# A change to a kernel

A Trainium2 kernel in raw Bass. Each change is traced through the code before it is run; then its result is given, and at the end why.

## The inputs

From the reference program:

~~~python
D_MODEL = 1024
BATCH = 1
SEQ = 1024
DEPTH = 1
GRID_W = 64
CTX_LEN = 256
HEAD_DIM = 64
A_HEADS = 8
A_KV_HEADS = 2
A_WINDOW = 128
A_BLOCK = 128
B_HEADS = 8
NA_MAX_KH = 8
NA_KW = 16
NA_ROW_BLOCK = 2
A_WIDTH = A_HEADS * HEAD_DIM
A_KV_WIDTH = A_KV_HEADS * HEAD_DIM
B_WIDTH = B_HEADS * HEAD_DIM
MIX_WIDTH = A_WIDTH + B_WIDTH
IN_COLS = A_WIDTH + 2 * A_KV_WIDTH + 3 * B_WIDTH
FFN_HIDDEN = -(-8 * D_MODEL // (3 * 256)) * 256
N_MOD = 6
ROPE_BASE = 10000.0
EPS = 1e-6
CHUNK = 64
N_MIXERS = 4
GLA_HEADS = 4
GLA_DK = (D_MODEL // 2) // GLA_HEADS
GLA_DV = D_MODEL // GLA_HEADS
GLA_GATE_RANK = 16
GLA_TAU = 16.0
GLA_IN = 2 * GLA_HEADS * GLA_DK + 2 * GLA_HEADS * GLA_DV + GLA_GATE_RANK
POOL_WINDOWS = (2, 4, 8, 16)
POOL_GROUPS = len(POOL_WINDOWS)
POOL_GW = D_MODEL // POOL_GROUPS
SSD_DINNER = 2 * D_MODEL
SSD_HEADDIM = 64
SSD_HEADS = SSD_DINNER // SSD_HEADDIM
SSD_GROUPS = 4
SSD_HPG = SSD_HEADS // SSD_GROUPS
SSD_STATE = 128
SSD_CONV = 4
SB_HEADS = 16
def setup_inputs(seed=0):
    out = dict(first_inputs(seed))
    for name, value in second_inputs(seed + 1).items():
        if name != "x":
            out[name + "_2"] = value
    return out
def setup_inputs(seed=0):
    import zlib
    import numpy as np
    out = dict(_drawn_inputs(seed))
    spreads = {}
    factors = {'norm1_g': 3.813,
     'qn_a': 8.0,
     'kn_a': 8.0,
     'sink_a': 8.0,
     'qn_b': 8.0,
     'kn_b': 8.0,
     'rpb_b': 8.0,
     'on_a': 3.027,
     'on_b': 3.03,
     'ffn_norm_w_2': 4.519,
     'final_norm_w_2': 2.851,
     'gla_norm_w_2': 5.305,
     'ffn_conv_b_2': 4.504}
    for name, (base, spread) in spreads.items():
        noise = np.random.default_rng([zlib.crc32(name.encode()), seed]).standard_normal(out[name].shape)
        drawn = base * np.exp(spread * noise) if base else spread * noise
        out[name] = __import__('jax').numpy.asarray(drawn.astype(out[name].dtype))
    for name, factor in factors.items():
        out[name] = (out[name] * factor).astype(out[name].dtype)
    return out
~~~

## The kernel

This version passes the check below. Parts that the changes do not touch are left out, as marked.

~~~python
from contextlib import ExitStack
import numpy as np
import concourse.bass as bass
from concourse import mybir
F = mybir.dt.float32
R = mybir.dt.float32r
BF = mybir.dt.bfloat16
ALU = mybir.AluOpType
ACT = mybir.ActivationFunctionType
AX = mybir.AxisListType.X
KB = 1024
BIG = 1.0e30
C_ID, C_ONE, C_BLK, C_PERM, C_SUF, C_DV, C_ML, C_MR = [128 * i for i in range(8)]
C_IND = 1024
C_EPS = 1026
C_N = 1032
V_BMOD, V_N1, V_QA, V_KA, V_QB, V_KB, V_ONA, V_ONB = 0, 48, 56, 57, 58, 59, 60, 64
V_N2, V_MIX, V_FFN, V_FIN, V_GLN, V_CW, V_CB = 68, 76, 84, 92, 100, 108, 240
V_N = 288
M_MOD, M_CMOD, M_G1, M_GC, M_QA, M_QB, M_G2, M_RAW = 0, 48, 64, 72, 80, 81, 82, 96
M_N = 144
DNG = [5, 5, 4, 4, 4]
NPM = 6
NH = 22
# ... lines 25 to 28 left out
    def ffn(gu, dn):
        out, h = [], 0
        order = ffn_order()
        for kind, a in order:
            if kind == "gu":
                out += [(gu + "g", a), (gu + "u", a)]
            else:
                out += [(dn, a * 8 + m) for m in range(8)]
        return out
# ... lines 38 to 43 left out
def ffn_order():
    order, done, start = [], 0, 0
    for g, n in enumerate(DNG):
        while done < min(start + n + 1, NH):
            order.append(("gu", done))
            done += 1
        order.append(("dn", g))
        start += n
    return order
def sqrt_table():
    return lambda e: e.preload_act_table_set("sqrt_and_others")
def activation(*a, **k):
    return lambda e: e.activation(*a, **k)
def matmul(*a, **k):
    return lambda e: e.matmul(*a, **k)
def memset(*a, **k):
    return lambda e: e.memset(*a, **k)
def reciprocal(*a, **k):
    return lambda e: e.reciprocal(*a, **k)
def scalar_tensor_tensor(*a, **k):
    return lambda e: e.scalar_tensor_tensor(*a, **k)
def tensor_copy(*a, **k):
    return lambda e: e.tensor_copy(*a, **k)
def tensor_reduce(*a, **k):
    return lambda e: e.tensor_reduce(*a, **k)
def tensor_scalar(*a, **k):
    return lambda e: e.tensor_scalar(*a, **k)
def tensor_tensor(*a, **k):
    return lambda e: e.tensor_tensor(*a, **k)
def tensor_tensor_reduce(*a, **k):
    return lambda e: e.tensor_tensor_reduce(*a, **k)
def transpose(*a, **k):
    return lambda e: e.transpose(*a, **k)
def build(nc, T, out):
    B0 = 16512
    names = {}
    def at(name, off, shape, dt):
        return nc.alloc_sbuf_tensor_at(name, shape, dt, offset=off)
    o = B0
    cst = at("cst", o, [128, C_N], F); o += C_N * 4
    vec = at("vec", o, [128, V_N], F); o += V_N * 4
    mv = at("mv", o, [128, M_N], F); o += M_N * 4
    idb = at("idb", o, [128, 128], BF); o += 256
    mlb = at("mlb", o, [128, 128], BF); o += 256
    mrb = at("mrb", o, [128, 128], BF); o += 256
    snk = at("snk", o, [128, 16], F); o += 64
    csl = at("csl", o, [128, 16], F); o += 64
    nmx = at("nmx", o, [128, 32], F); o += 128
    den = at("den", o, [128, 32], F); o += 128
    rdn = at("rdn", o, [128, 32], F); o += 128
    oss = at("oss", o, [128, 16], F); o += 64
    ors = at("ors", o, [128, 16], F); o += 64
    ege = at("ege", o, [128, 4, 16], F); o += 256
    dsn = at("dsn", o, [128, 32], F); o += 128
    o = (o + 31) // 32 * 32
    A_RAW, A_W = o, o + 12 * KB
# ... lines 100 to 102 left out
    AH = o
    hh = at("hh", o, [128, 8, 1024], R); o += 32 * KB
    hl = at("hl", o, [128, 8, 1024], R); o += 32 * KB
    U = o
    with ExitStack() as ctx:
        sem = lambda n: ctx.enter_context(nc.semaphore(n))
        S = [ctx.enter_context(nc.psum_tensor(f"S{i}", [128, 1024], F)) for i in range(3)]
        M = [ctx.enter_context(nc.psum_tensor(f"M{i}", [128, 512], F)) for i in range(2)]
        class Queue:
            def __init__(self, name):
                self.name, self.sem, self.n, self.items, self.seen = name, sem("s_" + name), 0, [], {}
            def wait(self, *toks):
                for s, v in toks:
                    if self.seen.get(s.name, 0) < v:
                        self.seen[s.name] = v
                        self.items.append(lambda e, s=s, v=v: e.wait_ge(s, v))
            def run(self, f, *toks):
                self.wait(*toks)
                self.items.append(f)
            def op(self, f, *toks):
                self.wait(*toks)
                self.n += 1
                self.items.append(lambda e: f(e).then_inc(self.sem, 1))
                return (self.sem, self.n)
        pe, act, dve, pool, sp = (Queue(n) for n in ("pe", "act", "dve", "pool", "sp"))
        def load(s, n, dst, src, *toks):
            sp.run(lambda e: e.dma_start(dst, src).then_inc(s, 16), *toks)
            return (s, 16 * n)
        class Ring:
            def __init__(self, n):
                self.n, self.i, self.readers, self.held = n, 0, [()] * n, None
            def take(self):
                if self.i % self.n == self.held:
                    self.i += 1
                k = self.i % self.n
                self.i += 1
                return k, self.readers[k]
        slots = Ring(3)
        mslot = Ring(2)
# ... lines 142 to 147 left out
        def src_of(kind, m):
            if kind == "mod":
                return T["w_mod0"][m], 1024
            if kind in ("d1", "d2"):
                g = m // 8
                k0, k = sum(DNG[:g]), DNG[g]
                return T["w_" + kind][m % 8][:, 128 * k0:128 * (k0 + k)], 128 * k
            return T["w_" + kind][m], 1024
        def load_slab():
            i = cur["load"]
            if i >= (len(plan) if raw_gate else NPM + 18):
                return
            cur["load"] += 1
            src, n = src_of(*plan[i])
            j = i % 3
            loaded[i] = load(s_raw[j], i // 3 + 1, raw[:, j, 0:n], src, *(raw_free[i - 3] if i >= 3 else ()), *raw_gate)
# ... lines 164 to 182 left out
        def split_ahead():
            while cur["split"] < min(at_slab["done"] + 2, at_slab["hold"]):
                split_slab()
        def next_slab(kind):
            i = at_slab["i"]
            at_slab["i"] += 1
            assert plan[i][0] == kind, (plan[i], kind)
            return split[i]
        def slab_done(w_i, tok):
            w_free[w_i] = (tok,)
            at_slab["done"] += 1
            split_ahead()
        class Product:
            def __init__(self, kind, kt, mm, hi, lo, toks, ctx_act=None):
                self.k_, self.w_i, wt = next_slab(kind)
                self.kt, self.mm, self.hi, self.lo, self.toks, self.cx = kt, mm, hi, lo, toks, ctx_act
                self.j, free = slots.take()
                pe.wait(*wt, *free)
                if ctx_act is not None:
                    self.jc, cfree = mslot.take()
                    pe.wait(*cfree)
            def step(self, k, count=False):
                kt, mm, j = self.kt, self.mm, self.j
                pe.wait(*self.toks[k])
                wk, vk = wh[:, self.k_, k, 0:mm], wl[:, self.k_, k, 0:mm]
                for n, (w, x) in enumerate(((wk, self.hi), (wk, self.lo), (vk, self.hi))):
# ... lines 209 to 220 left out
                return (pe.sem, pe.n)
        def gemm(kind, kt, mm, hi, lo, toks, fill=(), done=None, ctx_act=None):
            p = Product(kind, kt, mm, hi, lo, toks, ctx_act)
            fill = list(fill)
            for k in range(kt):
                t = p.step(k, done is not None)
                if done is not None:
                    done.append(t)
                if fill:
                    f = fill.pop(0)
                    if f is not None:
                        f()
            return (p.j, p.tok) if ctx_act is None else (p.j, p.jc, p.tok)
        def gemm_pair(kinds, mms, hi, lo, toks, ctx_act=None, fill=()):
            a = Product(kinds[0], 8, mms[0], hi, lo, toks, ctx_act)
            b = Product(kinds[1], 8, mms[1], hi, lo, toks, ctx_act)
# ... lines 237 to 247 left out
            return (a.j, a.tok), (b.j, b.tok)
        def all_of(toks):
            return tuple(x for t in toks for x in t)
        s_c = sem("s_c")
# ... lines 252 to 254 left out
        ID = cst[:, C_ID:C_ID + 128]
        EPS = cst[:, C_EPS:C_EPS + 1]
        hch = at("hch", U, [128, 8, 256], R)
        hcl = at("hcl", U + 8 * KB, [128, 8, 256], R)
        P_QB, P_KA, P_KB, P_V = U, U + 16 * KB, U + 21 * KB, U + 41 * KB
        P_QA, P_CS = U + 66 * KB, U + 82 * KB
        P_SQ, P_RS, P_RP, P_VT = U + 90 * KB, U + 95 * KB, U + 100 * KB, U + 100 * KB
# ... lines 262 to 279 left out
        def mt_load(n):
            t_mt[n] = load(s_mt[n % 4], n // 4 + 1, mtl[:, n % 4, :], T["w_modT"][n], *mt_done.get(n - 4, ()))
# ... lines 282 to 294 left out
        t_msk = act.op(activation(mrb[:, :], cst[:, C_MR:C_MR + 128], ACT.Copy))
# ... lines 296 to 299 left out
        def mt_sum(n):
            for i in range(2):
                c = (M_RAW, M_CMOD)[i] + NPM + n
                t = dve.op(tensor_tensor_reduce(mjk[:, :], mtl[:, n % 4, :], crow[:, i, :], 1.0, 0.0,
                           ALU.mult, ALU.add, mv[:, c:c + 1]), t_mt[n], t_crs, (dve.sem, dve.n))
            mt_done[n] = (t,)
# ... lines 306 to 327 left out
        slots.readers[j] = mslot.readers[jc] = (t,)
# ... lines 329 to 348 left out
        def xr(k, eng):
            t_xr[k] = eng.op(tensor_tensor(xw[:, k, :], xw[:, k, :], rs[:, :], ALU.mult), t_rs, t_xw[k])
# ... lines 351 to 367 left out
        mslot.readers[jm] = (t1, t2)
# ... lines 369 to 418 left out
        def stage1(u):
# ... lines 420 to 446 left out
            w = 1280 if cx else 1024
            t = act.op(activation(sq[:, 0:w], dst[:, 0:w], ACT.Square), st[u], *free_sq[0])
            pe.wait(t)
            blk = cst[:, C_BLK:C_BLK + 128]
            pe.run(matmul(S[j][:, 0:512], blk, sq[:, 0:512], start=True, stop=True))
            f = matmul(S[j][:, 512:1024], blk, sq[:, 512:1024], start=True, stop=True)
            if cx:
                pe.run(f)
                t = pe.op(matmul(M[jc][:, 0:256], blk, sq[:, 1024:1280], start=True, stop=True))
            else:
                t = pe.op(f)
            free_sq[0] = (t,)
            w = 1280 if cx else 1024
            tt = act.op(activation(rs[:, 0:1024], S[j][:, :], ACT.Ln, bias=EPS), t, *st.get("rs_free", ()))
            slots.readers[j] = (tt,)
            if cx:
                tt = act.op(activation(rs[:, 1024:1280], M[jc][:, 0:256], ACT.Ln, bias=EPS))
                mslot.readers[jc] = (tt,)
            tt = act.op(activation(rs[:, 0:w], rs[:, 0:w], ACT.Exp, scale=-0.5), tt)
            tt = dve.op(scalar_tensor_tensor(dst[:, 0:w], dst[:, 0:w], g, rs[:, 0:w], ALU.mult, ALU.mult), tt, t_qg, st[u])
            st["rs_free"] = (tt,)
            st[u, "n"] = tt
            t_ready[u] = (tt,)
        def stage2(u):
            kind, dst, g, rope = units[u]
            if not rope:
                return
            j, free = slots.take()
            pe.wait(st[u, "n"], *free)
            pm = cst[:, C_PERM:C_PERM + 128]
            pe.run(matmul(S[j][:, 0:512], pm, dst[:, 0:512], start=True, stop=True))
            t = pe.op(matmul(S[j][:, 512:1024], pm, dst[:, 512:1024], start=True, stop=True))
            ta = dve.op(tensor_tensor(rp[:, :], S[j][:, :], cs[:, 1, :], ALU.mult), t, t_cs, *free_rp[0], *free_vt[0])
            slots.readers[j] = (ta,)
            tb = pool.op(tensor_tensor(dst[:, 0:1024], dst[:, 0:1024], cs[:, 0, :], ALU.mult), t, t_cs, st[u, "n"])
            tb = pool.op(tensor_tensor(dst[:, 0:1024], dst[:, 0:1024], rp[:, :], ALU.add), ta, tb)
            free_rp[0] = (tb,)
            t_ready[u] = (tb,)
        nu = len(units)
        for s in range(nu):
            fill = [None] * 8
            if s >= 3:
                fill[0] = lambda: stage2(s - 3)
            if s >= 2:
                fill[3] = lambda: stage1(s - 1)
            if s == 2:
                stage1(0)
            stage0(s, fill)
        stage2(nu - 3)
        stage1(nu - 1)
        stage2(nu - 2)
        stage2(nu - 1)
        pp = at("pp", AH, [128, 3, 896], F)
        pth = at("pth", AH + 11 * KB, [128, 2, 7, 128], R)
        ptl = at("ptl", AH + 18 * KB, [128, 2, 7, 128], R)
        qs = at("qs", AH + 25 * KB, [128, 2, 1024], R)
        qx = at("qx", AH + 33 * KB, [128, 1024], R)
        kh = at("kh", AH + 41 * KB, [128, 2, 1280], R)
        kl = at("kl", AH + 51 * KB, [128, 2, 1280], R)
        osq = at("osq", AH + 37 * KB, [128, 512], F)
        ohl = at("ohl", AH + 61 * KB, [128, 2, 4, 64], F)
        vh = at("vh", U + 98 * KB, [128, 2, 10, 128], R)
        bt = at("bt", A_RAW, [128, 2, 1472], F)
        cb = at("cb", A_W, [128, 1024], F)
        mr = at("mr", A_W + 4 * KB, [128, 3, 1024], F)
        oa = at("oa", P_CS, [128, 8, 512], F)
        ob = at("ob", P_QA, [128, 8, 512], F)
        p1 = (st[nu - 1], *st["rs_free"], *free_sq[0], *free_vt[0], *free_rp[0])
        t_cb = load(sem("s_cb"), 1, cb[:, :], T["c_row"].to_broadcast([128, 1024]), *p1)
        t_sk = load(sem("s_sk"), 1, snk[:, 0:8], T["sink"].to_broadcast([128, 8]))
        t_cbs = act.op(activation(cb[:, :], cb[:, :], ACT.Silu), t_cb)
        t_snk = act.op(activation(snk[:, 8:16], snk[:, 0:8], ACT.Copy, scale=-1.0), t_sk)
        s_mr = [sem(f"s_mr{i}") for i in range(3)]
        mr_free, t_mods = {}, []
        def mod_load(n):
            if n < 32:
                st["mr", n] = load(s_mr[n % 3], n // 3 + 1, mr[:, n % 3, :], T["w_modT"][16 - NPM + n], *p1,
                                   *mr_free.get(n - 3, ()))
        def mod_col(n):
            r = mr[:, n % 3, :]
            t = pool.op(tensor_tensor(r, r, cb[:, :], ALU.mult), st["mr", n], t_cbs)
            return t
        def mod_sum(n, t):
            r = mr[:, n % 3, :]
            t = act.op(activation(r, r, ACT.Copy, accum_out=mv[:, M_RAW + 16 + n:M_RAW + 17 + n]), t)
            mr_free[n] = (t,)
            t_mods.append(t)
            mod_load(n + 3)
        s_bt = [sem("s_bt0"), sem("s_bt1")]
        bt_free, t_bt = {}, {}
        def bias_table(h):
            t_bt[h] = load(s_bt[h % 2], h // 2 + 1, bt[:, h % 2, :], T["bias"][h], *p1, *bt_free.get(h - 2, ()))
        def bias_neg(h):
            t_bt[h] = act.op(activation(bt[:, h % 2, :], bt[:, h % 2, :], ACT.Copy, scale=-1.0), t_bt[h])
        heads = []
        for p in range(4):
# ... lines 543 to 547 left out
        bcol = [6 * 64, 4 * 64, 896, 896, 896, 896, 2 * 64, 0]
        items = []
        for n, (kind, h, p) in enumerate(heads):
            for b in range(8):
                if kind == "a":
                    b0, b1 = max(b - 1, 0), min(b + 1, 7)
                    items.append((n, kind, h, p, b, 128 * b0, 128 * (b1 - b0 + 1)))
                else:
                    items.append((n, kind, h, p, b, start[b], size[b]))
        srd, ptr, pring, ptring = Ring(2), Ring(2), Ring(3), Ring(2)
        srd.readers = [slots.readers[0], slots.readers[1]]
        banks = [S[2][:, 0:512], S[2][:, 512:1024]]
        ptr.readers = [slots.readers[2], slots.readers[2]]
        o_free = [mslot.readers[0], mslot.readers[1]]
        it = {}
        q_rd, v_rd, t_qk, t_vh = {}, {}, {}, {}
        s_hd = [sem("s_hd0"), sem("s_hd1")]
        n_hd = [0, 0]
        def halves(n):
            return slice(64 * (n % 2), 64 * (n % 2) + 64), slice(64 - 64 * (n % 2), 128 - 64 * (n % 2))
        def prep_head(n):
            kind, h, p = heads[n]
            z = n % 2
            own, other = halves(n)
            src, u = (qa[:, p, :], 10 + p) if p < 4 else (qb[:, p - 4, :], 10 + p)
            free = q_rd.get(z, ())
            first = n < 2
            ta = act.op(activation(qs[own, z, :], src[own, :], ACT.Copy), *t_ready[u], *p1, *free)
            lo = dve if first else pool
            tb = lo.op(tensor_tensor(qx[own, :], src[own, :], qs[own, z, :].bitcast(F), ALU.subtract),
                       ta, *t_ready[u], *p1, *free, (pool.sem, pool.n))
            n_hd[z] += 1
            t = load(s_hd[z], n_hd[z], qs[other, z, :].bitcast(F), qx[own, :].bitcast(F), tb)
            if n < 2 or kind == "b":
                k, u = (ka[:, :], 0) if kind == "a" else (kb[:, p - 4, :], p - 3)
                ta = act.op(activation(kh[own, z, :], k[own, :], ACT.Copy), *t_ready[u], *p1, *free)
                tb = lo.op(tensor_tensor(kl[own, z, :], k[own, :], kh[own, z, :].bitcast(F), ALU.subtract),
                           ta, *t_ready[u], *p1, *free, (pool.sem, pool.n))
                load(s_hd[z], n_hd[z] + 1, kh[other, z, :].bitcast(F), kh[own, z, :].bitcast(F), ta)
                n_hd[z] += 2
                t = load(s_hd[z], n_hd[z], kl[other, z, :].bitcast(F), kl[own, z, :].bitcast(F), tb)
            t_qk[n] = (t, tb)
            if not first:
                pool.wait(tb)
        def keep_warm(n):
            bk, free = ptr.take()
            pe.wait(t_msk, *free)
            for _ in range(n):
                t = pe.op(matmul(banks[bk], idb[:, :], mlb[:, :].unsqueeze(1).to_broadcast([128, 4, 128]), start=True, stop=True))
            ptr.readers[bk] = (t,)
        def prep_v(n):
            z = n % 2
            c = 64 * n if n < 2 else 128 + 64 * (n - 8)
            u = 5 if n < 2 else 6 + (n - 8) // 2
            free = v_rd.get(z, ())
            v = vv[:, :, c:c + 64]
            h_, l_ = vh[:, z, :, 0:64], vh[:, z, :, 64:128]
            ta = act.op(activation(h_, v, ACT.Copy), *t_ready[u], *p1, *free)
            tb = pool.op(tensor_tensor(l_, v, h_.bitcast(F), ALU.subtract), ta, *t_ready[u], *p1, *free)
            t_vh[z, n >= 8] = (ta, tb)
        def qk(i):
            n, kind, h, p, b, k0, L = items[i]
            s_, free = srd.take()
            D = S[s_]
            z = n % 2
            Q = qs[:, z, 128 * b:128 * b + 128]
            pe.wait(*t_qk[n], t_msk, *free)
            w = 256 + L
            parts = [(0, 256, 1024, None)]
            n1 = min(256, L)
            if kind == "a":
                m = (256, mlb) if b > 0 else (384, mrb)
                parts.append((256, 256 + n1, k0, m))
                if L > 256:
                    parts.append((512, w, k0 + 256, (512, mrb)))
            else:
                parts += [(256, 512, k0, None), (512, w, k0 + 256, None)]
            for c0, c1, kc, m in parts:
                for x, K in enumerate((kh, kl)):
# ... lines 627 to 629 left out
                    else:
                        pe.run(f)
                if m is not None:
                    f = matmul(D[:, m[0]:m[0] + 128], idb[:, :], m[1][:, :], start=False, stop=True)
                    if c1 == w:
                        t = pe.op(f)
                    else:
                        pe.run(f)
            q_rd[z] = (t,)
            col = b + 8 * (n % 4)
            nm = nmx[:, col:col + 1]
            old = it.get(("col", col), ())
            if kind == "a":
                t = dve.op(tensor_reduce(nm, D[:, 0:w], AX, ALU.min), t, *old)
                t = dve.op(tensor_scalar(nm, nm, snk[:, 8 + h:9 + h], None, ALU.min), t, t_snk)
            else:
                bc = bcol[b]
                t = dve.op(tensor_reduce(nm, D[:, 0:256], AX, ALU.min), t, *old)
                t = dve.op(tensor_tensor_reduce(D[:, 256:w], D[:, 256:w], bt[:, h % 2, bc:bc + L], 1.0, nm,
                           ALU.add, ALU.min, nm), t, t_bt[h])
                bt_free[h] = (t,)
            it[i] = (s_, w, t, col, old)
        def ex(i):
            s_, w, t, col, old = it[i]
            D, nm = S[s_], nmx[:, col:col + 1]
            pk, pfree = pring.take()
            t = act.op(activation(pp[:, pk, 0:w], D[:, 0:w], ACT.Exp, bias=nm, scale=-1.0,
                       accum_out=den[:, col:col + 1]), t, *pfree, *old)
            srd.readers[s_] = (t,)
            it[i] = (pk, t)
        def tr(i):
            n, kind, h, p, b, k0, L = items[i]
            pk, t = it[i]
            pe.wait(t)
            nt = (256 + L + 127) // 128
            tk, tfree = ptring.take()
            toks = []
            for half in range(2):
                tiles = list(range(4 * half, min(4 * half + 4, nt)))
                if not tiles:
                    continue
                bk, free = ptr.take()
                pe.wait(*free)
                for x in tiles:
                    f = transpose(banks[bk][:, 128 * (x - 4 * half):128 * (x - 4 * half) + 128],
                                  pp[:, pk, 128 * x:128 * x + 128], ID)
                    if x == tiles[-1]:
                        tp = pe.op(f)
                    else:
                        pe.run(f)
                pring.readers[pk] = (tp,)
                src = banks[bk][:, 0:128 * len(tiles)]
                H, Lo = (y[:, tk, 4 * half:4 * half + len(tiles), :].rearrange("p a b -> p (a b)") for y in (pth, ptl))
                ta = act.op(activation(H, src, ACT.Copy), tp, *tfree)
                tb = dve.op(tensor_tensor(Lo, src, H.bitcast(F), ALU.subtract), tp, ta, *tfree)
                toks += [ta, tb]
                ptr.readers[bk] = (ta, tb)
            it[i, "t"] = (tk, toks, nt)
        def av(i):
            n, kind, h, p, b, k0, L = items[i]
            tk, toks, nt = it[i, "t"]
            ok = b // 4
            pe.wait(*toks)
            if b % 4 == 0:
                pe.wait(*o_free[ok], *t_vh[n % 2, kind == "b"])
            tiles = [8, 9] + [k0 // 128 + x for x in range(nt - 2)]
            O = M[ok][:, 128 * (b % 4):128 * (b % 4) + 128]
            for x, v in enumerate(tiles):
                V = vh[:, n % 2, v, :]
                pe.run(matmul(O, pth[:, tk, x, :], V, start=x == 0, stop=False))
                f = matmul(O, ptl[:, tk, x, :], V, start=False, stop=x == nt - 1)
                if x == nt - 1:
                    t = pe.op(f)
                else:
                    pe.run(f)
            ptring.readers[tk] = (t,)
            v_rd[n % 2] = (t,)
            if b % 4 == 3:
                late.append(lambda: normalise(n, kind, h, b, ok, t, it[i][1]))
        late = []
        def normalise(n, kind, h, b, ok, t, te):
            c = 8 * (n % 4) + 4 * ok
            dst = (oa if kind == "a" else ob)[:, 4 * ok:4 * ok + 4, 64 * h:64 * h + 64]
            dc = den[:, c:c + 4]
            if kind == "a":
                te = act.op(activation(dsn[:, c:c + 4], nmx[:, c:c + 4], ACT.Exp, bias=snk[:, h:h + 1]), te, t_sk)
                te = dve.op(tensor_tensor(dc, dc, dsn[:, c:c + 4], ALU.add), te)
            r = dve.op(reciprocal(rdn[:, c:c + 4], dc), te)
            R4 = rdn[:, c:c + 4].unsqueeze(2).to_broadcast([128, 4, 64])
            O4 = M[ok][:, :].rearrange("p (a b) -> p a b", b=128)
            ta = dve.op(tensor_tensor(dst, O4[:, :, 0:64], R4, ALU.mult), t, r, *p1)
            tb = dve.op(tensor_tensor(ohl[:, ok, :, :], O4[:, :, 64:128], R4, ALU.mult), *it.get(("ohl", ok), ()))
            o_free[ok] = (tb,)
            tb = pool.op(tensor_tensor(dst, dst, ohl[:, ok, :, :], ALU.add), ta, tb)
            it["ohl", ok] = (tb,)
            for x in range(4):
                it["col", c + x] = (r,)
            it[kind, "o"] = tb
        def out_square(n, b):
            c = 8 * n + b
            st["osq"] = act.op(activation(osq[:, :], (oa, ob)[n][:, b, :], ACT.Square, accum_out=oss[:, c:c + 1]),
                               it["ab"[n], "o"], *st.get("osq_t", ()), *p1)
            st["osq_t"] = (st["osq"],)
        def out_scale(n, b, eng):
            buf, c = (oa, ob)[n][:, b, :], 8 * n + b
            t_on[n, b] = eng.op(tensor_scalar(buf, buf, ors[:, c:c + 1], None, ALU.mult), st["or", n])
        def out_ln(n):
            o8 = slice(8 * n, 8 * n + 8)
            st["ln", n] = act.op(activation(ors[:, o8], oss[:, o8], ACT.Ln, bias=EPS, scale=1.0 / 512), st["osq"])
        def out_exp(n):
            o8 = slice(8 * n, 8 * n + 8)
            st["or", n] = act.op(activation(ors[:, o8], ors[:, o8], ACT.Exp, scale=-0.5), st["ln", n])
        t_on = {}
        t_pz = dve.op(memset(pp[:, :, 832:896], 0.0), *p1)
        pe.wait(t_pz)
        bias_table(0)
        bias_table(1)
        for n in range(3):
            mod_load(n)
        prep_head(0)
        prep_head(1)
        prep_v(0)
        prep_v(1)
        NI = len(items)
        keep_warm(60)
        for i in range(NI + 2):
            if i < NI:
                n, kind, h, p, b = items[i][:5]
                if kind == "b" and b == 0:
                    bias_neg(h)
                qk(i)
                if b == 7 and kind == "b" and h + 2 < 8:
                    bias_table(h + 2)
                if b == 1 and 1 <= n < 15:
                    prep_head(n + 1)
                if b == 4 and 7 <= n < 15:
                    prep_v(n + 1)
            if late:
                late.pop(0)()
            if 1 <= i < 4:
                keep_warm(8)
            if 1 <= i <= NI:
                tr(i - 1)
            if i < NI:
                ex(i)
            if i >= 2:
                av(i - 2)
            if i % 4 == 1 and i < 128:
                t_mc = mod_col(i // 4)
            if i % 4 == 3 and i < 128:
                mod_sum(i // 4, t_mc)
            if 68 <= i < 76:
                out_square(0, i - 68)
            if i == 76:
                out_ln(0)
                out_exp(0)
            if i % 4 == 3 and 79 <= i < 111:
                out_scale(0, (i - 79) // 4, pool)
            if i == NI - 1:
                raw_gate.extend(bt_free[6] + bt_free[7])
                for _ in range(3):
                    load_slab()
            if i == NI:
                for b in range(4):
                    out_square(1, b)
        late.pop(0)()
        for b in range(4, 8):
            out_square(1, b)
        out_ln(1)
        w_gate.extend([t_mods[-1], t_cbs])
        at_slab["hold"] = len(plan)
        split_ahead()
        t = dve.op(tensor_tensor(mv[:, M_MOD + 16:M_MOD + 48], mv[:, M_RAW + 16:M_RAW + 48],
                   vec[:, V_BMOD + 16:V_BMOD + 48], ALU.add), t_mods[-1])
        t_mod = dve.op(scalar_tensor_tensor(mv[:, M_G2:M_G2 + 8], mv[:, M_MOD + 32:M_MOD + 40], 1.0,
                       vec[:, V_N2:V_N2 + 8], ALU.add, ALU.mult), t)
        xt = at("xt", U, [128, 8, 1024], F)
        x2 = at("x2", U + 32 * KB, [128, 1024], F)
        sqt = at("sqt", U + 36 * KB, [128, 2, 1024], F)
        rs2 = at("rs2", U + 44 * KB, [128, 1024], F)
        tt_ = at("tt_", U + 48 * KB, [128, 3, 1024], F)
        s_xt = [sem(f"s_xt{i}") for i in range(8)]
        att_done = (it["b", "o"], (pe.sem, pe.n))
        t_xt = [(load(s_xt[k], 1, xt[:, k, :], T["xT"][k][:, 0:1024], *att_done),) for k in range(8)]
        slots.readers = [srd.readers[0], srd.readers[1], ptr.readers[0] + ptr.readers[1]]
        mslot.readers = [o_free[0], o_free[1]]
        t_h = [()] * 8
        def turn(k):
            n, f_ = k // 4, k % 4
            buf, g = (oa, ob)[n], vec[:, V_ONA + k:V_ONA + k + 1]
            for half in range(2):
                j, free = mslot.take()
                pe.wait(*free)
                for b in range(4):
                    pe.wait(t_on[n, 4 * half + b])
                    f = transpose(M[j][:, 128 * b:128 * b + 128], buf[:, 4 * half + b, 128 * f_:128 * f_ + 128], ID)
                    if b == 3:
                        t = pe.op(f)
                    else:
                        pe.run(f)
                r = slice(512 * half, 512 * half + 512)
                ta = act.op(activation(hh[:, k, r], M[j][:, :], ACT.Copy, scale=g), t, *att_done, st["osq"])
                tb = dve.op(scalar_tensor_tensor(hl[:, k, r], M[j][:, :], g, hh[:, k, r].bitcast(F),
                            ALU.mult, ALU.subtract), ta, *att_done)
                mslot.readers[j] = (ta, tb)
                t_h[k] += (ta, tb)
        turn(0)
        out_exp(1)
        for b in range(8):
            out_scale(1, b, pool if b % 2 else dve)
        turn(1)
        turn(2)
        sqr = Ring(2)
        x2s = {"tok": (), "free": ()}
        def square(k, tok, X):
            a, free = sqr.take()
            if k == 6:
                act.run(sqrt_table())
            t = act.op(activation(sqt[:, a, :], X[:, k, :], ACT.Square), *tok, *free, *x2s.get("ovl", ()))
            if k == 0:
                t = pool.op(tensor_copy(x2[:, :], sqt[:, a, :]), t, *x2s["free"])
            elif k < 7:
                t = pool.op(tensor_tensor(x2[:, :], x2[:, :], sqt[:, a, :], ALU.add), t, *x2s["tok"])
            else:
                x2s["last"] = (a, t)
            sqr.readers[a] = (t,)
            if k < 7:
                x2s["tok"] = (t,)
        def rstd(dst, free_dst=()):
            j, free = slots.take()
            one = cst[:, C_ONE:C_ONE + 128]
            a, t7 = x2s["last"]
            pe.wait(*free, *x2s["tok"])
            for c in (0, 512):
                pe.run(matmul(S[j][:, c:c + 512], one, x2[:, c:c + 512], start=True, stop=False))
            t = [pe.op(matmul(S[j][:, c:c + 512], one, sqt[:, a, c:c + 512], start=False, stop=True), t7)
                 for c in (0, 512)]
            x2s["free"] = sqr.readers[a] = (t[1],)
            for i, c in enumerate((0, 512)):
                r = dst[:, c:c + 512]
                t[i] = act.op(activation(r, S[j][:, c:c + 512], ACT.Sqrt, bias=EPS), t[i], *free_dst)
                slots.readers[j] = (t[i],)
                t[i] = dve.op(reciprocal(r, r), t[i])
            return t[1]
        ttr = Ring(3)
        def normed(G, SH, toks):
            t_rs = rstd(rs2)
            out_, ys = [], {}
            def first(k):
                a, free = ttr.take()
                y = tt_[:, a, :]
                t = dve.op(scalar_tensor_tensor(y, xt[:, k, :], G[:, k:k + 1], rs2[:, :], ALU.mult, ALU.mult),
                           t_rs, *toks[k], *free)
                s = None if SH is None else SH[:, k:k + 1]
                if s is not None and k % 2:
                    t = act.op(activation(y, y, ACT.Identity, bias=s), t)
                if s is None or k % 2:
                    ta = act.op(activation(hh[:, k, :], y, ACT.Copy), t)
                else:
                    ta = act.op(activation(hh[:, k, :], y, ACT.Identity, bias=s), t)
                ys[k] = (a, y, s, ta)
            first(0)
            for k in range(8):
                if k < 7:
                    first(k + 1)
                a, y, s, ta = ys[k]
                h = hh[:, k, :].bitcast(F)
                if s is None or k % 2:
                    tb = (pool if k % 2 else dve).op(tensor_tensor(hl[:, k, :], y, h, ALU.subtract), ta)
                else:
                    tb = dve.op(scalar_tensor_tensor(hl[:, k, :], y, s, h, ALU.add, ALU.subtract), ta)
                ttr.readers[a] = (tb,)
                out_.append((ta, tb))
            return out_
        fin = None
        def residual(k, j, t, gate, sq_last):
            f = (scalar_tensor_tensor(xt[:, k, :], S[j][:, :], gate, xt[:, k, :], ALU.mult, ALU.add)) \
                if gate is not None else (tensor_tensor(xt[:, k, :], S[j][:, :], xt[:, k, :], ALU.add))
            t = dve.op(f, t, t_mod, *t_xt[k])
            slots.readers[j] = (t,)
            t_xt[k] = (t,)
            if sq_last:
                square(k, (t,), xt)
                if fin is not None and k < 7:
                    t_xt[k] = (act.op(activation(xt[:, k, :], xt[:, k, :], ACT.Copy,
                                                 scale=vec[:, V_FIN + k:V_FIN + k + 1]), (act.sem, act.n), t),)
        x2s["ovl"] = att_done
        x2s["free"] = att_done
        pair = gemm_pair(("out", "out"), (128, 128), hh, hl, t_h,
                         fill=[lambda k=k: turn(k) for k in range(3, 8)] + [lambda: None] * 3)
        for m in range(8):
            j, t = pair[m] if m < 2 else gemm("out", 8, 128, hh, hl, t_h)
            residual(m, j, t, mv[:, M_MOD + 16 + m:M_MOD + 17 + m], True)
        fh = at("fh", U + 60 * KB, [128, 6, 1024], R)
        fl = at("fl", U + 84 * KB, [128, 6, 1024], R)
# ... lines 925 to 928 left out
        def emit_hidden(j_, y, ty, r, ring_k):
            q = j_ % 6
            ta = dve.op(tensor_copy(fh[:, q, :], y), ty, *hid_free.get(j_ - 6, ()))
            tb = pool.op(tensor_tensor(fl[:, q, :], y, fh[:, q, :].bitcast(F), ALU.subtract), ty, ta)
            hid[j_] = (ta, tb)
            return tb
        def down(kind, g, gate, final):
            k0, n = sum(DNG[:g]), DNG[g]
            for m in range(8):
# ... lines 938 to 940 left out
                for k in range(n):
                    q = (k0 + k) % 6
                    pe.wait(*hid[k0 + k])
                    for i_, (w, x) in enumerate(((wh, fh), (wh, fl), (wl, fh))):
                        stt, en = k == 0 and i_ == 0, k == n - 1 and i_ == 2
# ... lines 946 to 959 left out
        sgr.readers = prr.readers = None
        sgr.readers, prr.readers = [all_of(t_h)] * 2, [all_of(t_h)] * 2
        x2s["ovl"] = ()
        for kind, a in ffn_order():
# ... lines 964 to 980 left out
        ttr.readers = [prr.readers[0] + prr.readers[1] + sgr.readers[0] + sgr.readers[1]] * 3
# ... lines 982 to 1004 left out
        slots.readers[j] = (t_glr,)
        jg, gfree = mslot.take()
        jd, dfree = slots.take()
        slots.held = jd
        Z, Dm = S[jd][:, 0:512], S[jd][:, 512:1024]
        dec = {"z": dfree, "d": dfree, "g": ffn_done, "gd": []}
        def decay_a(i):
            t = pe.op(matmul(Z, glr[0:17, 128 * i:128 * i + 128], wg2[0:17, :], start=True, stop=True),
                      t_glr, t_w2, *dec["z"])
            g = ge[:, 0, :]
            ta = act.op(activation(g, Z, ACT.Abs), t, *dec["g"])
            ta = act.op(activation(g, g, ACT.Exp, scale=-1.0), ta)
            ta = act.op(activation(g, g, ACT.Ln, bias=1.0), ta)
            tb = dve.op(scalar_tensor_tensor(gz[:, 0, :], Z, 0.0, g, ALU.min, ALU.subtract), ta, t, *dec["g"])
            dec["z"] = dec["t"] = (tb,)
# ... lines 1020 to 1033 left out
        def decay(i):
            return [None, lambda: decay_a(i), None, None, None, None, lambda: decay_b(i)]
# ... lines 1036 to 1074 left out
        kvr.readers = [mslot.readers[0], mslot.readers[1]]
# ... lines 1076 to 1117 left out
        def scan_step(h, c):
            kv(h, c)
            if len(lag) > 2:
                oo()
        def head_squares(h, t):
            for d in range(2):
                ta = act.op(activation(gsq[:, d, :], go_[:, h % 2, d, :], ACT.Square), t, *free_gsq[0])
            st["hs"] = pool.op(tensor_tensor(gsq[:, 0, :], gsq[:, 0, :], gsq[:, 1, :], ALU.add), ta)
        def head_norm(h):
# ... lines 1127 to 1134 left out
            O = vo[:, h, :, :].rearrange("p a b -> p (a b)")
# ... lines 1136 to 1141 left out
        def scan_fill(x):
            if not 0 <= x <= 9:
                return ()
            h, half = x // 2, x % 2
            steps = [lambda c=c: scan_step(h, 8 * half + c) for c in range(8)] if x < 8 else \
                [lambda: (oo() if lag else None)] * 3 + [None] * 5
            if half == 1 and h > 0:
                inner = steps[3]
                steps[3] = lambda: ((inner() if inner else None), head_norm(h - 1))
            return steps
# ... lines 1152 to 1184 left out
        ttr.readers = [all_of(t_h)] * 3
# ... lines 1186 to 1191 left out
        sqr.readers = [x2s["tok"] + x2s["free"]]
        t_z = [dve.op(memset(ub[:, i, 0:2], 0.0), *t, *x2s["tok"]) for i in range(2)]
        ubr = Ring(2)
        ubr.readers = [(t_z[1],), (t_z[1],)]
        tring = {0: all_of(t_h), 1: all_of(t_h)}
        hid_free = {}
        def conv(j, t, buf, which, n):
            a, free = ubr.take()
            x = buf[:, 0, :]
            t0 = act.op(activation(ub[:, a, 2:1026], S[j][:, :], ACT.Copy), t, *free)
            w = [vec[:, V_CW + 44 * i + n:V_CW + 44 * i + n + 1] for i in range(3)]
            t1 = act.op(activation(x, S[j][:, :], ACT.Identity, scale=w[2], bias=vec[:, V_CB + n:V_CB + n + 1]),
                        *tring[which])
            slots.readers[j] = (t1,)
            t2 = dve.op(scalar_tensor_tensor(x, ub[:, a, 1:1025], w[1], x, ALU.mult, ALU.add), t0, t1)
            t3 = dve.op(scalar_tensor_tensor(x, ub[:, a, 0:1024], w[0], x, ALU.mult, ALU.add), t2)
            ubr.readers[a] = (t3,)
            return t3
        fin = []
        for kind, a in ffn_order():
# ... lines 1212 to 1237 left out
        for k, ta in fin:
# ... lines 1239 to 1243 left out
        def _(e):
            for f in pe.items:
                f(e)
        @block.scalar
        def _(e):
            for f in act.items:
                f(e)
        @block.vector
        def _(e):
            for f in dve.items:
                f(e)
        @block.gpsimd
        def _(e):
            for f in pool.items:
                f(e)
        @block.sync
        def _(e):
            for f in sp.items:
                f(e)
# ... lines 1263 to 1286 left out
    dc = np.zeros((128, 23, 64), int)
    ok = np.zeros((128, 23, 64), bool)
# ... lines 1289 to 1304 left out
def cols(v):
    return np.ascontiguousarray(v).reshape(-1, 128).T
def slabs(w):
    k, m = w.shape
    return np.ascontiguousarray(w.reshape(k // 128, 128, m // 128, 128).transpose(2, 1, 0, 3)).reshape(m // 128, 128, k)
def layout(i):
    f = np.float32
    A = {}
    cst, cs = constants()
# ... lines 1314 to 1348 left out
    dr, dc, ok = bias_index()
# ... lines 1350 to 1362 left out
def kernel(**inputs):
# ... lines 1364 to 1367 left out
    T = {}
    for name, a in arrays.items():
        T[name] = nc.dram_tensor(f"in_{name}", a.shape, mybir.dt.from_np(a.dtype), kind="ExternalInput").ap()
    T["spill"] = nc.dram_tensor("spill", (8, 128, 1024), F).ap()
    out = nc.dram_tensor("out_0", (8, 128, 1024), F, kind="ExternalOutput").ap()
# ... lines 1373 to 1377 left out
~~~

## The check

Each version is built for the chip and then run in the instruction-level simulator with its race detector on. The run must end, and the outputs must be finite and agree with the reference within bounds. A version can fail by a data race, a semaphore race, a deadlock, NaN or inf, wrong values, a read of memory that it has not written, or a refusal by the build. The simulator fills memory that was never written with NaN and refuses most reads of bytes that still belong to an earlier tile. The race detector takes semaphore waits and drains, with what follows from them, as order. Queue order serves between TensorE's matmuls and transposes, except in the row-tile case below; on another engine it does not order a compute instruction's write after an earlier compute instruction's read, whatever the distance. It also counts as data races, when nothing orders them, two engines on one PSUM bank and 32-partition quadrant, reads included; two matmuls from different row tiles of one tiling mode into one bank and quadrant; and two Pool instructions in which different Q7 cores both read or both write the same 16 partitions, the cores being counted from each operand's start partition. A wait on an engine's compute instruction covers its earlier compute instructions. Most reads of SBUF or PSUM bytes last written under another tensor's name are refused, padding included.

## Change 1, to the kernel above

~~~diff
--- before.py
+++ after.py
@@ -50,8 +50,8 @@
         order.append(("dn", g))
         start += n
     return order
-def sqrt_table():
-    return lambda e: e.preload_act_table_set("sqrt_and_others")
+def ln_table():
+    return lambda e: e.preload_act_table_set("natural_log")
 def activation(*a, **k):
     return lambda e: e.activation(*a, **k)
 def matmul(*a, **k):
@@ -497,14 +497,14 @@
         stage2(nu - 2)
         stage2(nu - 1)
         pp = at("pp", AH, [128, 3, 896], F)
-        pth = at("pth", AH + 11 * KB, [128, 2, 7, 128], R)
-        ptl = at("ptl", AH + 18 * KB, [128, 2, 7, 128], R)
+        pt = at("pt", AH + 11 * KB, [128, 2, 2, 7, 128], R)
         qs = at("qs", AH + 25 * KB, [128, 2, 1024], R)
         qx = at("qx", AH + 33 * KB, [128, 1024], R)
         kh = at("kh", AH + 41 * KB, [128, 2, 1280], R)
         kl = at("kl", AH + 51 * KB, [128, 2, 1280], R)
         osq = at("osq", AH + 37 * KB, [128, 512], F)
-        ohl = at("ohl", AH + 61 * KB, [128, 2, 4, 64], F)
+        ii = at("ii", AH + 39 * KB, [128, 64], F)
+        ot = at("ot", AH + 61 * KB, [128, 2, 256], F)
         vh = at("vh", U + 98 * KB, [128, 2, 10, 128], R)
         bt = at("bt", A_RAW, [128, 2, 1472], F)
         cb = at("cb", A_W, [128, 1024], F)
@@ -558,7 +558,8 @@
         srd.readers = [slots.readers[0], slots.readers[1]]
         banks = [S[2][:, 0:512], S[2][:, 512:1024]]
         ptr.readers = [slots.readers[2], slots.readers[2]]
-        o_free = [mslot.readers[0], mslot.readers[1]]
+        oring, otr = Ring(2), Ring(2)
+        oring.readers = [mslot.readers[0], mslot.readers[1]]
         it = {}
         q_rd, v_rd, t_qk, t_vh = {}, {}, {}, {}
         s_hd = [sem("s_hd0"), sem("s_hd1")]
@@ -611,7 +612,10 @@
             D = S[s_]
             z = n % 2
             Q = qs[:, z, 128 * b:128 * b + 128]
-            pe.wait(*t_qk[n], t_msk, *free)
+            pe.wait(*free)
+            if i >= 3:
+                join(i - 3, s_)
+            pe.wait(*t_qk[n], t_msk)
             w = 256 + L
             parts = [(0, 256, 1024, None)]
             n1 = min(256, L)
@@ -639,6 +643,7 @@
             col = b + 8 * (n % 4)
             nm = nmx[:, col:col + 1]
             old = it.get(("col", col), ())
+            it[i, "j"] = (take_out(i - 3, s_, t),) if i >= 3 else ()
             if kind == "a":
                 t = dve.op(tensor_reduce(nm, D[:, 0:w], AX, ALU.min), t, *old)
                 t = dve.op(tensor_scalar(nm, nm, snk[:, 8 + h:9 + h], None, ALU.min), t, t_snk)
@@ -655,7 +660,7 @@
             pk, pfree = pring.take()
             t = act.op(activation(pp[:, pk, 0:w], D[:, 0:w], ACT.Exp, bias=nm, scale=-1.0,
                        accum_out=den[:, col:col + 1]), t, *pfree, *old)
-            srd.readers[s_] = (t,)
+            srd.readers[s_] = (t, *it[i, "j"])
             it[i] = (pk, t)
         def tr(i):
             n, kind, h, p, b, k0, L = items[i]
@@ -679,7 +684,7 @@
                         pe.run(f)
                 pring.readers[pk] = (tp,)
                 src = banks[bk][:, 0:128 * len(tiles)]
-                H, Lo = (y[:, tk, 4 * half:4 * half + len(tiles), :].rearrange("p a b -> p (a b)") for y in (pth, ptl))
+                H, Lo = (pt[:, tk, y, 4 * half:4 * half + len(tiles), :].rearrange("p a b -> p (a b)") for y in (0, 1))
                 ta = act.op(activation(H, src, ACT.Copy), tp, *tfree)
                 tb = dve.op(tensor_tensor(Lo, src, H.bitcast(F), ALU.subtract), tp, ta, *tfree)
                 toks += [ta, tb]
@@ -688,43 +693,46 @@
         def av(i):
             n, kind, h, p, b, k0, L = items[i]
             tk, toks, nt = it[i, "t"]
-            ok = b // 4
-            pe.wait(*toks)
-            if b % 4 == 0:
-                pe.wait(*o_free[ok], *t_vh[n % 2, kind == "b"])
+            ok, free = oring.take()
+            pe.wait(*toks, *free, *t_vh[n % 2, kind == "b"])
             tiles = [8, 9] + [k0 // 128 + x for x in range(nt - 2)]
-            O = M[ok][:, 128 * (b % 4):128 * (b % 4) + 128]
             for x, v in enumerate(tiles):
-                V = vh[:, n % 2, v, :]
-                pe.run(matmul(O, pth[:, tk, x, :], V, start=x == 0, stop=False))
-                f = matmul(O, ptl[:, tk, x, :], V, start=False, stop=x == nt - 1)
+                f = matmul(M[ok][:, 0:256], vh[:, n % 2, v, :], pt[:, tk, :, x, :], start=x == 0, stop=x == nt - 1)
                 if x == nt - 1:
                     t = pe.op(f)
                 else:
                     pe.run(f)
             ptring.readers[tk] = (t,)
             v_rd[n % 2] = (t,)
+            o_, ofree = otr.take()
+            t = act.op(activation(ot[:, o_, :], M[ok][:, 0:256], ACT.Copy), t, *ofree, *p1)
+            oring.readers[ok] = (t,)
+            it[i, "o"] = (o_, t)
+        def join(i, s_):
+            o_, t = it[i, "o"]
+            pe.wait(t, t_ii)
+            pe.run(matmul(S[s_][:, 960:1024], ot[:, o_, 0:128], ii[:, :], start=True, stop=False))
+            t = pe.op(matmul(S[s_][:, 960:1024], ot[:, o_, 128:256], ii[:, :], start=False, stop=True))
+            otr.readers[o_] = (t,)
+            return t
+        def take_out(i, s_, t):
+            n, kind, h, p, b, k0, L = items[i]
+            buf = oa if kind == "a" else ob
+            t = dve.op(tensor_copy(buf[:, b, 64 * h:64 * h + 64], S[s_][:, 960:1024]), t, *p1)
             if b % 4 == 3:
-                late.append(lambda: normalise(n, kind, h, b, ok, t, it[i][1]))
-        late = []
-        def normalise(n, kind, h, b, ok, t, te):
-            c = 8 * (n % 4) + 4 * ok
-            dst = (oa if kind == "a" else ob)[:, 4 * ok:4 * ok + 4, 64 * h:64 * h + 64]
-            dc = den[:, c:c + 4]
-            if kind == "a":
-                te = act.op(activation(dsn[:, c:c + 4], nmx[:, c:c + 4], ACT.Exp, bias=snk[:, h:h + 1]), te, t_sk)
-                te = dve.op(tensor_tensor(dc, dc, dsn[:, c:c + 4], ALU.add), te)
-            r = dve.op(reciprocal(rdn[:, c:c + 4], dc), te)
-            R4 = rdn[:, c:c + 4].unsqueeze(2).to_broadcast([128, 4, 64])
-            O4 = M[ok][:, :].rearrange("p (a b) -> p a b", b=128)
-            ta = dve.op(tensor_tensor(dst, O4[:, :, 0:64], R4, ALU.mult), t, r, *p1)
-            tb = dve.op(tensor_tensor(ohl[:, ok, :, :], O4[:, :, 64:128], R4, ALU.mult), *it.get(("ohl", ok), ()))
-            o_free[ok] = (tb,)
-            tb = pool.op(tensor_tensor(dst, dst, ohl[:, ok, :, :], ALU.add), ta, tb)
-            it["ohl", ok] = (tb,)
-            for x in range(4):
-                it["col", c + x] = (r,)
-            it[kind, "o"] = tb
+                c = 8 * (n % 4) + b - 3
+                dst, dc, te = buf[:, b - 3:b + 1, 64 * h:64 * h + 64], den[:, c:c + 4], it[i][1]
+                if kind == "a":
+                    te = act.op(activation(dsn[:, c:c + 4], nmx[:, c:c + 4], ACT.Exp, bias=snk[:, h:h + 1]), te, t_sk)
+                    te = dve.op(tensor_tensor(dc, dc, dsn[:, c:c + 4], ALU.add), te)
+                r = dve.op(reciprocal(rdn[:, c:c + 4], dc), te, *it.get(("rdn", c), ()))
+                R4 = rdn[:, c:c + 4].unsqueeze(2).to_broadcast([128, 4, 64])
+                to = pool.op(tensor_tensor(dst, dst, R4, ALU.mult), t, r)
+                it["rdn", c] = (to,)
+                for x in range(4):
+                    it["col", c + x] = (r,)
+                it[kind, "o"] = to
+            return t
         def out_square(n, b):
             c = 8 * n + b
             st["osq"] = act.op(activation(osq[:, :], (oa, ob)[n][:, b, :], ACT.Square, accum_out=oss[:, c:c + 1]),
@@ -740,6 +748,7 @@
             o8 = slice(8 * n, 8 * n + 8)
             st["or", n] = act.op(activation(ors[:, o8], ors[:, o8], ACT.Exp, scale=-0.5), st["ln", n])
         t_on = {}
+        t_ii = dve.op(tensor_tensor(ii[:, :], cst[:, C_ID:C_ID + 64], cst[:, C_ID + 64:C_ID + 128], ALU.add), *p1)
         t_pz = dve.op(memset(pp[:, :, 832:896], 0.0), *p1)
         pe.wait(t_pz)
         bias_table(0)
@@ -752,7 +761,7 @@
         prep_v(1)
         NI = len(items)
         keep_warm(60)
-        for i in range(NI + 2):
+        for i in range(NI + 3):
             if i < NI:
                 n, kind, h, p, b = items[i][:5]
                 if kind == "b" and b == 0:
@@ -764,15 +773,17 @@
                     prep_head(n + 1)
                 if b == 4 and 7 <= n < 15:
                     prep_v(n + 1)
-            if late:
-                late.pop(0)()
+            if i >= NI:
+                z, free = srd.take()
+                pe.wait(*free)
+                srd.readers[z] = (take_out(i - 3, z, join(i - 3, z)),)
             if 1 <= i < 4:
                 keep_warm(8)
             if 1 <= i <= NI:
                 tr(i - 1)
             if i < NI:
                 ex(i)
-            if i >= 2:
+            if 2 <= i < NI + 2:
                 av(i - 2)
             if i % 4 == 1 and i < 128:
                 t_mc = mod_col(i // 4)
@@ -792,7 +803,6 @@
             if i == NI:
                 for b in range(4):
                     out_square(1, b)
-        late.pop(0)()
         for b in range(4, 8):
             out_square(1, b)
         out_ln(1)
@@ -812,7 +822,7 @@
         att_done = (it["b", "o"], (pe.sem, pe.n))
         t_xt = [(load(s_xt[k], 1, xt[:, k, :], T["xT"][k][:, 0:1024], *att_done),) for k in range(8)]
         slots.readers = [srd.readers[0], srd.readers[1], ptr.readers[0] + ptr.readers[1]]
-        mslot.readers = [o_free[0], o_free[1]]
+        mslot.readers = [oring.readers[0], oring.readers[1]]
         t_h = [()] * 8
         def turn(k):
             n, f_ = k // 4, k % 4
@@ -844,7 +854,7 @@
         def square(k, tok, X):
             a, free = sqr.take()
             if k == 6:
-                act.run(sqrt_table())
+                act.run(ln_table())
             t = act.op(activation(sqt[:, a, :], X[:, k, :], ACT.Square), *tok, *free, *x2s.get("ovl", ()))
             if k == 0:
                 t = pool.op(tensor_copy(x2[:, :], sqt[:, a, :]), t, *x2s["free"])
@@ -866,11 +876,9 @@
                  for c in (0, 512)]
             x2s["free"] = sqr.readers[a] = (t[1],)
             for i, c in enumerate((0, 512)):
-                r = dst[:, c:c + 512]
-                t[i] = act.op(activation(r, S[j][:, c:c + 512], ACT.Sqrt, bias=EPS), t[i], *free_dst)
-                slots.readers[j] = (t[i],)
-                t[i] = dve.op(reciprocal(r, r), t[i])
-            return t[1]
+                t[i] = act.op(activation(dst[:, c:c + 512], S[j][:, c:c + 512], ACT.Ln, bias=EPS), t[i], *free_dst)
+            slots.readers[j] = (t[1],)
+            return act.op(activation(dst[:, :], dst[:, :], ACT.Exp, scale=-0.5), t[1])
         ttr = Ring(3)
         def normed(G, SH, toks):
             t_rs = rstd(rs2)
~~~

### Trace

1. Hunks in order.
- Preload name: `sqrt_and_others` becomes `natural_log`.
- `pth`/`ptl` merge into `pt` [128,2,2,7,128] at AH+11 KB. New `ii` [128,64] at AH+39 KB; `ot` [128,2,256] replaces `ohl` at AH+61 KB.
- Rings `oring` (M[0], M[1]) and `otr` (slots of `ot`) replace `o_free`.
- `qk` calls `join(i-3, s_)` before the score matmuls and `take_out(i-3, s_, t)` after them.
- `ex` adds the take-out token to `srd.readers`.
- `tr` writes `pt[:, tk, 0/1]`.
- `av` makes V stationary, 256 output columns, and ScalarE copies M[ok] to `ot`. `join` writes S[s_][:, 960:1024]; `take_out` copies that to `oa`/`ob` and normalises on Pool.
- `t_ii` writes `ii`.
- The loop runs to NI+3 with three tail joins; `late` goes.
- `mslot.readers` comes from `oring`; `rstd` uses Ln and Exp.

2. Layout. `pt` holds 2·2·7·128·4 = 14336 B, AH+11 to AH+25 KB, ending where `qs` starts. `osq` ends at AH+39 KB; `ii` takes 256 B, below `kh` at AH+41. `kl` ends at AH+61; `ot` takes 2048 B to AH+63, inside the 64 KB of `hh`/`hl`. `ii` is written by `t_ii` behind `*p1` and read behind `t_ii`. `ot` is written behind `*p1`. The later `hh`/`hl` writes wait `att_done`, whose PE count includes the last join.

3. Arithmetic. M[ok] row d<64 is Vhi·P, row 64+d is Vlo·P; columns 0:128 carry Phi, 128:256 Plo. `ii[p,c] = ID[p,c] + ID[p,64+c]`, so the two join matmuls sum four terms into out[q,c]: the same terms the old code summed. The moving operand `pt[:, tk, :, x, :]` is [128,2,128], 256 columns, under one bank. ScalarE reads PSUM and writes SBUF; Pool touches only `oa`/`ob` and `rdn` in SBUF. All operands are legal for their engines.

4. Do join and scores spoil each other's bits? Scores use columns 0:w, and `pp` is 896 wide, so 960:1024 is disjoint. Columns 512:1024 of S are one bank. The join group opens and closes before any score matmul, and the Trainium skill page "TensorE: Matmul & The Clock Gate" states that matmuls start and end in program order. A later first matmul clears bits only, so the joined data stays. Lines 627 to 629, with the score start flags, are left out.

5. Main-loop bank use. Trip 3: `srd.take()` gives slot 1, readers (ex(1)); `join(0,1)` waits on av(0)'s copy, queued on trip 2. The VectorE copy waits on the last score matmul `t`. The reduces follow on the same engine, and ex(3) waits on a reduce token, which covers the earlier copy. Trip 5 reuses slot 1 behind `(t, *it[i,"j"])`. In `av`, PE waits `*free` from `oring`, the ScalarE copy of item i-2. `ot` slot reuse: av(2) on trip 4 waits `otr.readers[0]`, join(0) of trip 3. Every access here has a wait.

6. Column reuse. `it["col", c+x]` for columns 4..7 of head n is set in qk of item 8n+10, long before head n+4 reads it at item 8n+36. `rdn` waits on `it["rdn", c]`. `it[7][1]` is still the ex token, since `tr` stores under `(i,"t")`. `out_square(0, 0)` on trip 68 waits on item 63's normalisation, made on trip 66. That part holds.

7. Tail trips, NI = 128 (16 heads × 8 blocks).
- Trip 128: slot 0, readers from ex(126); `take_out(125)`, b=5, no normalisation. av(126) follows.
- Trip 129: slot 1; `take_out(126)`, b=6; av(127) follows.
- Trip 130: slot 0, behind trip 128's copy; `take_out(127)`, b=7, normalises blocks 4..7 of head 15.
No token is used before it exists and no wait is circular.

8. Is `out_square(1, 0..3)` on trip 128 ordered? It reads `ob[:, 0:4, :]` behind `it["b","o"]`. Item 123 (b=3) is taken out in qk(126), trip 126, and its Pool multiply is the newest `it["b","o"]`. Earlier heads' multiplies precede it on Pool. The copies of items 124 and 125 write blocks 4 and 5, other bytes. After the loop, blocks 4..7 wait on item 127's token. Closed by `it[kind, "o"] = to`.

9. Waits that left with `normalise`. `o_free` is replaced by `oring.readers`, ScalarE copies, which `turn` waits on. `slots.readers[0]` is trip 130's copy, which PE issued behind trip 128's copy, itself behind ex(126). `slots.readers[1]` is trip 129's copy, behind ex(127). `ob` sits at P_QA over `qa`: does the new VectorE copy of item 64 (trip 67) come after the last `qa` reads? It waits on qk(67)'s matmul; PE earlier waited `t_qk[7]`, which includes the Pool subtract `tb` that waited on `ta`. The `qa` readers are therefore complete. `oa` over `cs` is behind `*p1`, which holds `free_rp`.

10. `qx` is [128,1024] at AH+33 KB, 4096 B, ending at AH+37 KB; no overlap with `osq` or `ii`. `dsn[:, c:c+4]` is rewritten four heads later by ScalarE behind ex of that item, which waits `*old` = r, a VectorE token after the add that read `dsn`. That wait covers the read.

11. `rstd`. The Ln of half 0 waits on t[0], Ln of half 1 on t[1]; separate banks, so the first Ln runs beside a matmul on the other bank. The Exp waits t[1], which covers the first Ln. `slots.readers[j] = (t[1],)` covers both PSUM reads. exp(-0.5·ln(s+eps)) equals 1/sqrt(s+eps). The write of `dst` is still first made by ScalarE behind `*free_dst` and t[i]; the removed reciprocal carried only its own Sqrt wait, and readers now wait on the Exp.

12. The preload name. Does a set `natural_log` exist? The Trainium skill page "ScalarE: Activation LUTs" lists `natural_log_exp_and_others` in a table of five sets and does not say whether the table is complete. It says names resolve at compile time and a load is placed before each activation that needs one. An unknown name would be refused at build; the printed lines do not settle it.

13. Precision. `ot` and `ii` are float32, and the join multiplies by 0 and 1; the AV sum now includes hi and lo halves in separate columns, added in PSUM in fp32. Ln with Exp already forms the norms in `stage1`; Exp's measured error of about 165 ULP is near 2e-5 relative, small but against bounds that are not printed.

14. Weighing. No race, stale read or cycle follows from the printed lines. The riskiest new access is the VectorE copy from S[s_][:, 960:1024], in the bank shared with scores; it is closed by waiting on the last score matmul and by `srd.readers[s_] = (t, *it[i, "j"])`. The open risks are the set name at build, then precision. The forecast is a pass.

Verdict before the run: it passes the check (chance of passing: 70 in 100).

### Result

The version passed the check.

## Why change 1 passed

A near version failed with a data race:

~~~text
PsumBankConflict: PSUM bank conflict (core 0): Activation READ(S1) and the earlier DVE READ(S1) both use PSUM bank 3, partitions 0-31, and nothing orders them: the earlier instruction is DVE instruction #142 and engine Activation is only synchronized with DVE instructions through #141.
Prior Instruction I-16950 : DVE TensorCopy out=[dt.float32@oa_99_set:[[4096, 128], [1, 64]]] in=[dt.float32@S1_set+960:[[1024, 128], [1, 64]]]  update:S[s_dve]++1
[cut]
~~~

From that version to this one:

~~~diff
--- before.py
+++ after.py
@@ -614,5 +614,6 @@
             Q = qs[:, z, 128 * b:128 * b + 128]
             pe.wait(*free)
-            tj = join(i - 3, s_) if i >= 3 else None
+            if i >= 3:
+                join(i - 3, s_)
             pe.wait(*t_qk[n], t_msk)
             w = 256 + L
@@ -643,4 +644,5 @@
             nm = nmx[:, col:col + 1]
             old = it.get(("col", col), ())
+            it[i, "j"] = (take_out(i - 3, s_, t),) if i >= 3 else ()
             if kind == "a":
                 t = dve.op(tensor_reduce(nm, D[:, 0:w], AX, ALU.min), t, *old)
@@ -653,5 +655,4 @@
                 bt_free[h] = (t,)
             it[i] = (s_, w, t, col, old)
-            it[i, "j"] = (take_out(i - 3, s_, tj),) if i >= 3 else ()
         def ex(i):
             s_, w, t, col, old = it[i]
~~~

The riskiest access is the new VectorE copy in `take_out`, which reads `S[s_][:, 960:1024]`. That is the upper bank of the score slot, and `ex` reads the same bank on ScalarE whenever w exceeds 512. The rule comes from the Trainium skill page "PSUM — Partial Sum Buffer": two engines on one bank and quadrant collide, reads and disjoint columns included.

The passing version issues `it[i, "j"] = (take_out(i - 3, s_, t),)` before the reduces. The copy waits on the last score matmul `t`. `ex` waits on the last VectorE token of `qk`, which covers the earlier copy. PE reuses the slot behind `(t, *it[i, "j"])`.

The near version put `take_out(i - 3, s_, tj)` after `it[i] = (s_, w, t, col, old)`. The copy became the VectorE instruction just after the token that `ex` waits on. The message matches: DVE TensorCopy #142 from `S1_set+960` into `oa`, with Activation synchronized only through #141, both in bank 3. The message as shown does not print the Activation instruction; in the printed attention loop the only ScalarE read of S[1] is the Exp in `ex`. By the skill page such a collision raises an error on the chip; neither version was run there.

The trace in hindsight. The forecast was right. Step 5 decided it: `ex` waits on the last VectorE token of `qk` (for item 3 the `tensor_scalar` after the reduce, which the step loosely calls a reduce token), which covers the earlier copy, the very order the near version broke.

Step 9 slips in saying that PE issued trip 130's copy: VectorE issues the copy, behind the join that PE issued after waiting on trip 128's copy.

Step 4 rested on left-out lines for the score start flags. Step 12 left the name `natural_log` open; the build accepted it. Step 13 left precision open against unprinted bounds; the values passed in the simulator. Step 14 named the right access but credited the matmul wait and `srd.readers`, omitting step 5's order.

To carry over. When a change parks a second result in spare columns of a PSUM bank that another engine also reads, check that the two readers are ordered, for instance that the new reader is issued before the compute instruction of its own engine whose token the other engine waits on. Disjoint columns do not separate two engines on one bank and quadrant.
